# A change to a kernel

A Trainium2 kernel in raw Bass. Each change is traced through the code before it is run; then its result is given, and at the end why.

## The inputs

From the reference program:

~~~python
D_MODEL = 1024
BATCH = 1
SEQ = 1024
DEPTH = 1
DEC_BATCH = 8
DEC_SEQ = 4
PAST_LEN = 4096
PAGE_SIZE = 128
POOL_WINDOWS = (2, 4, 8, 16)
N_POOL_GROUPS = len(POOL_WINDOWS)
POOL_WIDTH = D_MODEL // 2
POOL_GROUP = POOL_WIDTH // N_POOL_GROUPS
POOL_HIST = max(POOL_WINDOWS) - 1
ATTN_GROUPS = ((128, 1), (512, 4), (2048, 16))
N_ATTN_GROUPS = len(ATTN_GROUPS)
HEAD_DIM = 64
HEADS_PER_GROUP = D_MODEL // 256
GROUP_WIDTH = HEADS_PER_GROUP * HEAD_DIM
ROPE_THETA = 10000.0
QB = 128
D_FF = 11 * D_MODEL // 4
CONV_W = 3
RMS_EPS = 1e-6
GATE_OFF = POOL_WIDTH + 3 * N_ATTN_GROUPS * GROUP_WIDTH
IN_WIDTH = GATE_OFF + 2 * D_MODEL
kernel_name = 'hybrid_pool_dilated_attn_convffn_step'
_drawn_inputs = setup_inputs
def setup_inputs(seed: int = 0) -> dict:
    key = jax.random.key(seed)
    ks = iter(jax.random.split(key, 32))
    def nrm(shape, scale):
        return scale * jax.random.normal(next(ks), shape, jnp.float32)
    wb = [min(w, PAST_LEN) for w, _ in ATTN_GROUPS]
    kvs = (DEPTH, DEC_BATCH)
    hd = (HEADS_PER_GROUP, HEAD_DIM)
    return {
        'x_prompt': nrm((BATCH, SEQ, D_MODEL), 1.0),
        'x_sample': nrm((DEC_BATCH, DEC_SEQ, D_MODEL), 1.0),
        'state_pool': nrm((DEPTH, DEC_BATCH, POOL_HIST, POOL_WIDTH), 1.0),
        'cache_k_w128': nrm(kvs + (wb[0],) + hd, 1.0),
        'cache_v_w128': nrm(kvs + (wb[0],) + hd, 1.0),
        'cache_k_w512': nrm(kvs + (wb[1],) + hd, 1.0),
        'cache_v_w512': nrm(kvs + (wb[1],) + hd, 1.0),
        'cache_k_w2048': nrm(kvs + (wb[2],) + hd, 1.0),
        'cache_v_w2048': nrm(kvs + (wb[2],) + hd, 1.0),
        'state_ffn_conv': nrm((DEPTH, DEC_BATCH, CONV_W - 1, 2 * D_FF), 1.0),
        'norm_mix_pre': 1.0 + nrm((DEPTH, D_MODEL), 0.05),
        'norm_mix_post': 1.0 + nrm((DEPTH, D_MODEL), 0.05),
        'norm_ffn_pre': 1.0 + nrm((DEPTH, D_MODEL), 0.05),
        'norm_ffn_post': 1.0 + nrm((DEPTH, D_MODEL), 0.05),
        'w_in': nrm((DEPTH, D_MODEL, IN_WIDTH), D_MODEL ** -0.5),
        'b_gate': nrm((DEPTH, 2 * D_MODEL), 0.1),
        'pool_w': nrm((DEPTH, N_POOL_GROUPS, POOL_GROUP, POOL_GROUP), POOL_GROUP ** -0.5),
        'pool_scale': 1.0 + nrm((DEPTH, POOL_WIDTH), 0.1),
        'w_branch_pool': nrm((DEPTH, POOL_WIDTH, D_MODEL), POOL_WIDTH ** -0.5),
        'w_branch_attn': nrm((DEPTH, GROUP_WIDTH, D_MODEL), GROUP_WIDTH ** -0.5),
        'w_out': nrm((DEPTH, D_MODEL, D_MODEL), D_MODEL ** -0.5),
        'ffn_w_up': nrm((DEPTH, D_MODEL, 2 * D_FF), D_MODEL ** -0.5),
        'ffn_conv_w': nrm((DEPTH, CONV_W, 2 * D_FF), CONV_W ** -0.5),
        'ffn_conv_b': nrm((DEPTH, 2 * D_FF), 0.02),
        'ffn_w_down': nrm((DEPTH, D_FF, D_MODEL), D_FF ** -0.5),
    }
def setup_inputs(seed=0):
    import zlib
    import numpy as np
    out = dict(_drawn_inputs(seed))
    spreads = {}
    factors = {'ffn_conv_b': 3.542}
    for name, (base, spread) in spreads.items():
        noise = np.random.default_rng([zlib.crc32(name.encode()), seed]).standard_normal(out[name].shape)
        drawn = base * np.exp(spread * noise) if base else spread * noise
        out[name] = __import__('jax').numpy.asarray(drawn.astype(out[name].dtype))
    for name, factor in factors.items():
        out[name] = (out[name] * factor).astype(out[name].dtype)
    return out
~~~

## The kernel

This version passes the check below. Parts that the changes do not touch are left out, as marked.

~~~python
from contextlib import ExitStack
import numpy as np
import concourse.bass as bass
from concourse import mybir
F32 = mybir.dt.float32
F32R = mybir.dt.float32r
ALU = mybir.AluOpType
ACT = mybir.ActivationFunctionType
AX_X = mybir.AxisListType.X
P = 128
D = 1024
KC = D // P
# ... lines 13 to 15 left out
T = TP + TS
# ... lines 17 to 30 left out
NTILE = 9
# ... lines 32 to 37 left out
U0 = NG * 8
# ... lines 39 to 47 left out
def constants():
# ... lines 49 to 52 left out
    both = np.concatenate([cos, -sin, sin], axis=1)
# ... lines 54 to 65 left out
    cnt = np.ones((P, 4, 16), np.float32)
# ... lines 67 to 69 left out
def build(nc, io):
    ctx = ExitStack()
    with ctx:
# ... lines 73 to 75 left out
        def at(offset):
            place = [base + offset]
            def sb(name, shape, dt=F32):
                t = nc.alloc_sbuf_tensor_at(name, shape, dt, offset=place[0])
                place[0] += -(-4 * int(np.prod(shape[1:])) // 64) * 64
                assert place[0] <= nc.sbuf_usable_end, name
                return t
            sb.end = lambda: place[0] - base
            return sb
# ... lines 85 to 94 left out
        rstd = sb("rstd", [P, 2, NTILE])
# ... lines 96 to 108 left out
        assert sb.end() == PNAT + 4 * D
# ... lines 110 to 123 left out
        xnat = sb("xnat", [P, NTILE, D])
# ... lines 125 to 140 left out
        sb = at(W_END)
        xr = [sb(f"xr{s}", [P, D]) for s in range(4)]
        hn = [sb(f"hn{s}", [P, D]) for s in range(2)]
        par_a = sb("par_a", [NPAR_A, P])
        par_b = sb("par_b", [NPAR_B, P])
        assert sb.end() <= ROPE
        Y = X_END
        sb = at(Y)
        poolT_hi = sb("poolT_hi", [P, 4, T], F32R)
        poolT_lo = sb("poolT_lo", [P, 4, T], F32R)
        Z = sb.end()
        merged = sb("merged", [P, KC, T])
        SPT = sb.end()
        sPT = sb("sPT", [P, NG, P])
        SPT_END = sb.end()
        sct = sb("sct", [P, NG, P])
        srow = sb("srow", [P, NG, 3, DH])
        snew = sb("snew", [P, NT, 2, DH])
        smp = [at(SAT_END)("smp0", [P, HK, 2 * TS], F32R), sb("smp1", [P, HK, 2 * TS], F32R)]
        assert QKV_END <= Z
        sb, sb_ = at(PNAT), at(SPT)
        vnat = [sb(f"vnat{s}", [P, GW]) for s in range(3)] + [sb_("vnat3", [P, GW])]
        assert sb.end() <= SAT_END and sb_.end() <= SPT_END
        sb = at(Z)
        vr = [sb(f"vr{s}", [P, GW]) for s in range(10)]
        QKT = sb.end()
        qkT = [sb(f"qkT{s}", [P, 4, P]) for s in range(3)]
        PM = sb.end()
        Pm = sb("Pm", [P, NH, 2 * P])
        PTm = sb("PTm", [P, NH, 2 * P])
        mask = sb("mask", [P, 3 * P])
        negm = sb("negm", [P, NH])
        ost = [sb(f"ost{s}", [P, OW]) for s in range(4)]
# ... lines 174 to 179 stand in the diff
        S_ = sb("S_", [P, NK])
        P_ = sb("P_", [P, NK])
        sq = sb("sq", [P, NT + 2, DH])
        sb = at(Y)
        sga = [sb(f"sga{s}", [P, T]) for s in range(2)]
        ba_stage = sb("ba_stage", [P, 2, D])
        ba_hi = sb("ba_hi", [P, 2, D], F32R)
        ba_lo = sb("ba_lo", [P, 2, D], F32R)
        assert sb.end() <= Z
        EW = 16 + TP + NB * 20
        sb = at(V)
        pext = sb("pext", [P, EW])
        psum_a = sb("psum_a", [P, EW])
        psum_b = sb("psum_b", [P, EW])
        zp = sb("zp", [P, T])
        zp_hi = sb("zp_hi", [P, T], F32R)
        zp_lo = sb("zp_lo", [P, T], F32R)
        pw_stage = sb("pw_stage", [P, 4, P])
        pw_hi = sb("pw_hi", [P, 4, P], F32R)
        pw_lo = sb("pw_lo", [P, 4, P], F32R)
        phist = sb("phist", [NB * HIST, PW])
        ptail = sb("ptail", [P, 4, HIST + TS])
        assert sb.end() <= Y
        sb = at(V)
        sg = sb("sg", [P, T])
        ct = sb("ct", [P, NG, OW])
        vt = [sb(f"vt{g}", [P, 1 if g == 0 else NT, GW]) for g in range(NG)]
        cnum = sb("cnum", [P, NG, GW])
        an = sb("an", [P, NTILE - 1, GW])
        cmx = sb("cmx", [P, NH])
        cd = sb("cd", [P, NG, NH])
        ce = sb("ce", [P, NG, NH])
        cwt = sb("cwt", [P, NG, NH])
# ... lines 213 to 217 left out
        wo_stage = [sb(f"wo_stage{k}", [P, D]) for k in range(4)]
        assert sb.end() <= Y
        BA_STAGE = Y + 2 * 4 * T
        wo_stage += [at(o)(f"wo_stage{4 + i}", [P, D]) for i, o in enumerate((BA_STAGE, BA_STAGE + 4 * D, TW, TW + 4 * D))]
        sb = at(HT)
        wo_hi = sb("wo_hi", [P, KC, D], F32R)
        wo_lo = sb("wo_lo", [P, KC, D], F32R)
# ... lines 225 to 227 left out
        mg_lo = at(Z)("mg_lo", [P, KC, T], F32R)
        row = at(PNAT)("row", [P, D])
        sb = at(Z + 4 * KC * T)
        gpost = sb("gpost", [P, D])
        gb2 = sb("gb2", [P, D])
        h2_hi, h2_f = at(Z)("h2_hi", [P, KC, T], F32R), at(Z)("h2_f", [P, KC, T])
# ... lines 234 to 236 left out
        xb = [at(XB + 4 * D * i)(f"xb{i}", [P, D]) for i in range(4)]
# ... lines 238 to 246 left out
        wd_hi = [sb("wd_hi0", [P, D], F32R), at(HT + 4 * HK * HALF)("wd_hi1", [P, D], F32R)]
        wd_lo = [sb("wd_lo0", [P, D], F32R), at(HT + 4 * HK * HALF + 4 * D)("wd_lo1", [P, D], F32R)]
# ... lines 249 to 252 left out
        wd_stage = [at(TW + 4 * D * i)(f"wd_stage{i}", [P, D]) for i in range(2)]
# ... lines 254 to 261 left out
        ws_sum = [at(XB + 4 * D + 4 * HK * P * i)(f"ws_sum{i}", [P, HK, P]) for i in range(4)]
        sb = at(XB + 3 * 4 * D)
# ... lines 264 to 267 left out
        sb = at(Z + 4 * KC * T)
# ... lines 269 to 273 left out
        for i, sb in ((2, at(Y)), (3, at(Z))):
            wd_stage.append(sb(f"wd_stage{i}", [P, D]))
            wd_hi.append(sb(f"wd_hi{i}", [P, D], F32R))
            wd_lo.append(sb(f"wd_lo{i}", [P, D], F32R))
# ... lines 278 to 280 left out
            assert sb.end() in (Y + 4 * HK * T, Z + 4 * HK * T)
        sb, sb_ = at(Y + 4 * HK * T), at(Z + 4 * HK * T)
        gfin = sb("gfin", [P, D])
        ytmp = [sb(f"ytmp{i}", [P, D]) for i in range(3)]
        fjunk = sb_("fjunk", [P, D])
        fsum = sb_("fsum", [TS, D])
# ... lines 287 to 289 left out
        PS = ctx.enter_context(nc.psum_tensor("PS", [P, 8, 512], F32))
# ... lines 291 to 295 left out
        x2s = nc.dram_tensor("x2s", (T, D), F32, kind="Internal").ap()
        xp, xs = io["x_prompt"][0], io["x_sample"].rearrange("b t d -> (b t) d")
        w_in = io["w_in"][0].rearrange("(k p) n -> p k n", p=P)
        w_bp = io["w_branch_pool"][0].rearrange("(k p) n -> p k n", p=P)
        w_ba = io["w_branch_attn"][0].rearrange("(k p) n -> p k n", p=P)
        w_out = io["w_out"][0].rearrange("(k p) n -> p k n", p=P)
        w_up = io["ffn_w_up"][0].rearrange("(k p) n -> p k n", p=P)
        w_dn = io["ffn_w_down"][0].rearrange("(k p) n -> k p n", p=P)
        yp, ys = io["y_prompt"][0], io["y_sample"].rearrange("b t d -> (b t) d")
        caches = [(io[f"cache_k_w{w}"][0].rearrange("b w h d -> b w (h d)"),
                   io[f"cache_v_w{w}"][0].rearrange("b w h d -> b w (h d)")) for w, _ in WINDOWS]
        outs = {(n, g, s): io[f"{n}{WINDOWS[g][0]}_{s}"][0].rearrange("b w h d -> b w (h d)")
# ... lines 308 to 340 left out
        pool_set = sem("pool_set")
# ... lines 342 to 347 left out
        gain_in = sem("gain_in")
# ... lines 349 to 351 left out
        hn_ready = [sem(f"hn_ready{n}") for n in range(2)]
        ht_turned = [sem(f"ht_turned{n}") for n in range(2)]
# ... lines 354 to 430 left out
        o_ss = sem("o_ss")
# ... lines 432 to 459 left out
        t_step, t_hi_done, t_lo_done, x2_out = a_scored, a_pT_lo, a_pv, a_pT
# ... lines 461 to 470 left out
        def _(sp):
# ... lines 472 to 475 left out
            def load_xr(n):
                if n >= 4:
                    sp.wait_ge(hn_ready[0], n - 3)
                if n < 8:
                    sp.dma_start(xr[n % 4][:, :], xp[n * P:n * P + P]).then_inc(xr_in[n % 4], 16)
                else:
                    sp.dma_start(xr[0][0:OWN, :], xp[LAST:TP]).then_inc(xr_in[0], 16)
                    sp.dma_start(xr[0][OWN:P, :], xs).then_inc(xr_in[0], 16)
# ... lines 484 to 507 left out
            sp.dma_start(rope[:, :, :], io["c_rope"]).then_inc(rope_in, 16)
# ... lines 509 to 516 left out
            def load_item(g, b):
# ... lines 518 to 522 left out
                sp.dma_start(qb[n % 2][:, :, :], zs[g, b * NT:b * NT + NT, 0:GW].partition_broadcast(P))\
# ... lines 524 to 571 left out
            sp.dma_start(pw_stage[:, :, :], io["pool_w"][0].rearrange("g c d -> c g d")).then_inc(phist_in, 16)
            sp.dma_start(phist[:, :], io["state_pool"][0].rearrange("b i c -> (b i) c")).then_inc(phist_in, 16)
# ... lines 574 to 596 left out
            def load_ga(i):
                for a in range(2):
                    c0 = GATE + D + (2 * i + a) * P
# ... lines 600 to 606 left out
            sp.dma_start(gpost[:, :], io["norm_mix_post"][0].partition_broadcast(P)).then_inc(gain_in, 16)
            sp.dma_start(gb2[:, :], io["norm_ffn_pre"][0].partition_broadcast(P)).then_inc(gain_in, 16)
# ... lines 609 to 622 left out
            ch = io["state_ffn_conv"][0].rearrange("b i (a f p) -> (b i) f a p", a=2, p=P)
# ... lines 624 to 641 left out
            for i, n in enumerate(ORDER):
# ... lines 643 to 646 left out
                if i + 4 < NTILE:
                    sp.wait_ge(hn_ready[1], i + 1)
                    load_x(i + 4)
            sp.wait_ge(pool_set, 2)
# ... lines 651 to 659 left out
            shift(io["pool_s"][0, :, 0:HIST - NT, :], io["state_pool"][0, :, NT:HIST, :])
# ... lines 661 to 681 left out
            sp.wait_ge(p_done, 7 * FC - 1 + U0)
            load_down(3)
            sp.wait_ge(p_done, 7 * FC + U0)
            sp.dma_start(gfin[:, :], io["norm_ffn_post"][0].partition_broadcast(P)).then_inc(gain_in, 16)
            def store_y(i):
                n = DOWN_ORDER[i]
                sp.wait_ge(y_ready, i + 1)
                dst, part = (ys, slice(0, TS)) if n == 8 else (yp[n * P:n * P + P], slice(0, P))
                sp.dma_start(dst, ytmp[i % 3][part, :]).then_inc(y_out[i % 3], 16)
            for q in range(NWD, len(DOWN)):
                load_down(q)
                if q == 8:
                    for i in range(2):
                        sp.wait_ge(act_out[i], 16 * (FC // 2))
                    for i in range(2):
                        rows = x2s[i * TP // 2:(i + 1) * TP // 2, :].rearrange("(n p) d -> p n d", p=P)
                        sp.dma_start(xnat[:, 4 * i:4 * i + 4, :], rows).then_inc(x_in[i], 16)
                    sp.dma_start(xnat[0:TS, 8, :], x2s[TP:T, :]).then_inc(x_in[2], 16)
                if q % FC == 8 and q > FC:
                    for x in range(3):
                        store_y(3 * (q // FC - 1) + x)
            for n in range(6, NTILE):
                store_y(n)
            for s in range(3):
                sp.wait_ge(y_out[s], 16 * 3)
            for s in range(3):
                sp.wait_ge(zr_out[s], zr_stored(2 * NTILE + 6 + s))
            sp.wait_ge(v_out, 16)
            for s in range(4):
                sp.wait_ge(vn_out[s], vn_stored(2, NU))
            sp.wait_ge(state_out, 16 * N_STATE)
            sp.wait_ge(cache_out, 16 * N_CACHE)
# ... lines 714 to 721 stand in the diff
                             (par_a[20:20 + 2 * FC, :], io["ffn_conv_b"][0].rearrange("(j p) -> j p", p=P)),
                             (par_a[20 + 2 * FC:NPAR_A, :], io["ffn_conv_w"][0, 2].rearrange("(j p) -> j p", p=P)),
                             (par_b[:, :], io["ffn_conv_w"][0, 0:2].rearrange("a (j p) -> (a j) p", p=P))):
                pool.dma_start(dst, src).then_inc(const_in, 16)
            def store_v(g, u):
                if u < NU:
                    pool.wait_ge(v_ready, g * NU + u + 1)
                else:
                    pool.wait_ge(s_step, 2 * g + 2)
                if u == NU:
                    pool.dma_start(zs[g, :, 2 * GW:QKV], vsm[0:TS, :]).then_inc(zsm_out, 16)
                elif g == 0:
                    pool.dma_start(outs["v", 0, "p"][0], vr[u][:, :]).then_inc(v_out, 16)
                else:
                    pool.dma_start(zv[g - 1, u * P:u * P + P, :], vnat[u % 4][:, :]).then_inc(vn_out[u % 4], 16)
                    if g == 2 or u >= 4:
                        r0 = u * P if g == 2 else (u - 4) * P
                        pool.dma_start(outs["v", g, "p"][0, r0:r0 + P, :], vnat[u % 4][:, :]).then_inc(vn_out[u % 4], 16)
            def store_qk(g, j):
                pool.wait_ge(rope_done, g * NTILE + j + 1)
                if j == 0:
                    pool.dma_start(zs[g, :, 0:2 * GW], zr[0][0:TS, :]).then_inc(zsm_out, 16)
                else:
                    pool.dma_start(keep_rows(outs["k", g, "p"][0], g, j - 1), zr[j % 3][:, GW:2 * GW]).then_inc(zr_out[j % 3], 16)
            def store_attn(g, u):
                n = g * NU + u
                pool.wait_ge(a_out, n + 1)
                pool.dma_start(rows_of(os_[g], g, u), ost[n % 4][:, :]).then_inc(ost_out[n % 4], 16)
            def sample_product(g, b):
                n = g * NB + b
                pool.wait_ge(sk_in[n % 2], 32 * (n // 2 + 1))
                k = kt[n % 2][:, 0:1, :].to_broadcast([P, NT, GW]) if g == 0 else kt[n % 2][:, :, :]
# ... lines 754 to 779 left out
            state(io["pool_p"][0, 0], pnat[0:HIST, :])
            for b in range(NB):
                state(io["pool_s"][0, b, HIST - NT:HIST, :], pnat[HIST + NT * b:HIST + NT * (b + 1), :])
# ... lines 783 to 798 left out
            def second_half(i):
                n = ORDER[i]
                a, b = max(n * P - HALF, 0), n * P + tile_of(n)[1] - HALF
                pool.wait_ge(t_step, U0 + 2 * HALF_TILES.index(i) + 2)
                pool.tensor_tensor(t_sum[3][:, :, a:b], t_sum[2][:, :, a:b], h1[:, 0:HK, a:b], ALU.subtract)
                pool.tensor_tensor(t_sum[4][:, :, a:b], h1[:, HK:KC, a:b], t_sum[2][:, :, a:b], ALU.subtract).then_inc(t_sums, 1)
            def low_t(count, n, b):
                pool.wait_ge(t_hi_done, U0 + count)
                pool.tensor_tensor(t_lo[n][:, :, b * BH:(b + 1) * BH], t_sum[n][:, :, b * BH:(b + 1) * BH],
                                   t_hi[n][:, :, b * BH:(b + 1) * BH].bitcast(F32), ALU.subtract).then_inc(t_sums, 1)
            for i in HALF_TILES[:3]:
                second_half(i)
            pool.wait_ge(x2_out, 16 * 7 + U0)
            pool.wait_ge(hn_ready[1], 7)
            sums(0)
            pool.wait_ge(o_mm, 9 + 2)
            pool.memset(chist[:, :, :], 0.0).then_inc(pool_set, 1)
            low_t(1, 2, 0)
            cp = io["conv_p"][0, 0].rearrange("i (a f p) -> i f a p", a=2, p=P)
            cs = io["conv_s"][0].rearrange("b i (a f p) -> (b i) f a p", a=2, p=P)
            def store(i, x, more=True):
                f = i * 2 + x
                pool.wait_ge(act_ready, f + 1)
                pool.dma_start(acts[bass.ds(f * P, P), :], cact[x][:, :]).then_inc(act_out[x], 16)
                if more:
                    sums(f + 2)
                pool.wait_ge(cnat_done, f + 1)
                pool.dma_start(cp[:, bass.ds(f, 1)].rearrange("r o a p -> r (o a) p"), cnat[0:2, :, :]).then_inc(cnat_out, 16)
                pool.dma_start(cs[:, bass.ds(f, 1)].rearrange("r o a p -> r (o a) p"), cnat[2:2 + 2 * NB, :, :])\
                    .then_inc(cnat_out, 16)
            sums(1)
            with pool.Fori(0, FC // 2 - 1) as i:
                for x in range(2):
                    store(i, x)
            for x in range(2):
                store(FC // 2 - 1, x, False)
        @block.tensor
# ... lines 836 to 843 stand in the diff
                pe.wait_ge(hn_ready[u], n + 1)
                pe.wait_ge(ht_done[u], n + 1)
                for c in range(KC):
                    last = pe.transpose(PS[:, bank + c // 4, (c % 4) * P:(c % 4 + 1) * P],
                                        tiles[s][:, c * P:(c + 1) * P], ident[:, :])
                last.then_inc(ht_turned[u], 1)
            def sample_rows(bank, w_hi, w_lo, width, k):
                passes = (((2 * TS, smp[k // HK][:, k % HK, :], w_hi), (TS, smp[k // HK][:, k % HK, 0:TS], w_lo)))
                for i, (rows, x, w) in enumerate(passes if k < KC - 1 else passes[::-1]):
                    last = pe.matmul(PS[0:rows, bank, 0:width], x, w[:, k, :], start=(k == 0 and i == 0), stop=(k == KC - 1 and i == 1))
                return last
            def v_slot(g, n):
                bank = n % 2
                if n >= 2:
                    pe.wait_ge(v_ready, g * NU + n - 1)
                else:
                    need(pe, rope_done, g * NTILE - 1 + n)
                if g == 0:
                    pe.wait_ge(ht_done[0], n + 1 + 2)
                for k in range(KC):
                    if n == 0:
                        pe.wait_ge(qw_lo, g * 16 + k + 1)
                    if n == NU:
                        last = sample_rows(bank, wv_hi, wv_lo, GW, k)
                        continue
                    for i, (x, w) in enumerate(((hT_hi, wv_hi), (hT_hi, wv_lo), (hT_lo, wv_hi))):
                        last = pe.matmul(PS[:, bank, 0:GW], tokens(x, 0, n, k), w[:, k, :],
                                         start=(k == 0 and i == 0), stop=(k == KC - 1 and i == 2))
                last.then_inc(v_done, 1)
            def qk_slot(g, j):
                bank = (j + 1) % 2
                if j >= 2:
# ... lines 876 to 1104 left out
            def turn_out(i):
                rows, bank = tile_of(ORDER[i])[1], 6 if i == 8 else 4 + 2 * (i % 2)
                pe.wait_ge(hn_ready[1], i + 1)
# ... lines 1108 to 1111 left out
                last.then_inc(ht_turned[1], 1)
# ... lines 1113 to 1182 left out
            for G in range(3):
                tiles = [(3 * G + x, (3 * G + x) % 4, x * P) for x in range(3)]
# ... lines 1185 to 1198 left out
                for f in range(FC - LATE):
                    pe.wait_ge(wd_lo_done, G * FC + f + 1)
                    for n, pair, t0 in [tiles[1], tiles[2], tiles[0]] if G == 0 else tiles:
                        if f == 0 and n == 0:
                            pe.wait_ge(c_out, 7 * FC + U0)
                        if f == 0 and n == 3:
                            pe.wait_ge(cnat_done, FC)
                        if f == 0 and n >= 4:
                            pe.wait_ge(f_free, n - 3)
                        mm = part(f, n, pair, t0)
                    mm.then_inc(wd_used, 1)
                    if G == 0 and f == 2:
                        turn_tails(FC - 1)
                late = [tiles[DOWN_ORDER[3 * G + x] - 3 * G] for x in range(3)]
                for x, (n, pair, t0) in enumerate(late):
                    for f in range(FC - LATE, FC):
                        pe.wait_ge(wd_lo_done, G * FC + f + 1)
                        mm = part(f, n, pair, t0)
                        if x == 2:
                            mm.then_inc(wd_used, 1)
                        elif f == FC - 1:
                            mm.then_inc(f_mm, 1)
        @block.scalar
        def _(act):
            def credit(s, n):
                act.nop().then_inc(s, n)
            credit(ss_done, 1)
            credit(sig_done, 1)
            def split_turned(u, n):
                t0, c0 = (TP, OWN) if n == 8 else (n * P, 0)
                bank = 2 + 2 * u + 2 * (n % 2)
                act.wait_ge(ht_turned[u], n + 1 + 2)
                act.activation(hT_hi[:, :, t0:t0 + P - c0],
                               PS[:, bank:bank + 2, :].rearrange("p b (c t) -> p (b c) t", t=P)[:, :, c0:P],
                               ACT.Copy).then_inc(ht_hi[u], 1)
                if n == 8:
                    for h in range(2):
# ... lines 1236 to 1242 stand in the diff
                act.wait_ge(xr_in[n % 4], 16 * (n // 4 + 1 + (n == 8)))
                act.wait_ge(ss_done, n + 1)
                act.activation(junk[:, :], xr[n % 4][:, :], ACT.Square, accum_out=ss[:, 0, n:n + 1]).then_inc(ss_done, 1)
                act.wait_ge(ss_done, n + 2)
                act.activation(rms[:, 0, n:n + 1], ss[:, 0, n:n + 1], ACT.Sqrt, bias=eps[:, 0:1], scale=1.0 / D)\
                   .then_inc(rms_done[0], 1)
            def split_qw(g, part, k):
                width, dst = ((GW, wv_hi), (2 * GW, wqk_hi))[part]
                act.wait_ge(qw_in[k % 4], g * 64 + 16 * (2 * part + k // 4 + 1))
                if k == 0:
                    need(act, (v_done, qk_done)[part], g * NTILE)
                act.activation(dst[:, k, :], qw_stage[k % 4][:, 0:width], ACT.Copy).then_inc(qw_hi, 1)
            def copy_v(g, n):
                if n == NU:
                    return
                act.wait_ge(v_done, g * NTILE + n + 1)
                if g:
                    need(act, vn_out[n % 4], vn_stored(g, n))
                act.activation((vnat[n % 4] if g else vr[n])[:, :], PS[:, n % 2, 0:GW], ACT.Copy).then_inc(v_ready, 1)
            def copy_turned(g, u):
                act.wait_ge(a_turned, g * NU + u + 1)
                act.activation(qkT[u % 3][:, :, :].rearrange("p c t -> p (c t)"), PS[:, 6 if g == 2 else 2, :],
                               ACT.Copy).then_inc(a_qkT, 1)
            def exps(g, u):
                n = g * NU + u
                lo = 0 if has_prev(g, u) else P
                act.wait_ge(a_negm, n + 1)
                for h in range(NH):
                    last = act.activation(Pm[:, h, lo:2 * P], Pm[:, h, lo:2 * P], ACT.Exp,
                                          bias=negm[:, h:h + 1], scale=SCALE,
                                          accum_out=ost[n % 4][:, GW + NH + h:GW + NH + h + 1])
                last.then_inc(a_exp, 1)
            def probs_out(g, u):
                n = g * NU + u
                b0 = 0 if has_prev(g, u) else 1
                act.wait_ge(a_pT, n + 1)
                need(act, a_pv, n)
                if g == 2:
                    act.activation(PTm[:, :, P:2 * P], PS[:, 5, :].rearrange("p (h k) -> p h k", h=NH), ACT.Copy).then_inc(a_pT_lo, 1)
                else:
                    act.activation(PTm[:, 0:2, b0 * P:2 * P], PS[:, 5, :].rearrange("p (h k) -> p h k", h=2)[:, :, b0 * P:2 * P],
                                   ACT.Copy).then_inc(a_pT_lo, 1)
            def beat(g, j):
                if 0 <= j - 4 < NU:
                    probs_out(g, j - 4)
                if 0 <= j - 2 < NU:
                    copy_turned(g, j - 2)
                if 0 <= j - 3 < NU:
                    exps(g, j - 3)
# ... lines 1292 to 1297 stand in the diff
                split_qw(0, 0, k)
            square(2)
            split_turned(0, 1)
            for n in range(NTILE):
                if n + 3 < NTILE:
                    square(n + 3)
                if n + 2 < NTILE:
                    split_turned(0, n + 2)
                if n < KC:
                    split_qw(0, 1, n)
                copy_v(0, n)
            act.wait_ge(par_turned, 1)
            act.activation(cols[:, :], PS[:, 6, 0:NPAR_A + NPAR_B], ACT.Copy).then_inc(par_done, 1)
            def split_tw(pair, s, kc):
                act.wait_ge(tw_in[s], pair * 16 + 16)
                act.wait_ge(tp_done[s], pair)
                act.activation(tw_hi[s][:, 0:kc, :], tw_stage[s][:, 0:kc, :], ACT.Copy).then_inc(tw_hi_done, 1)
            def pool_ext(m):
                s = m % 2
                act.wait_ge(tp_done[s], m // 2 + 1)
                act.wait_ge(pool_hist_t, 1)
                if m:
                    act.wait_ge(p_zp, m)
                act.activation(pext[:, 16:16 + 2 * BW], PS[:, 3 * s:3 * s + 2, 0:BW], ACT.Copy)
                act.activation(pext[:, 16 + 2 * BW:16 + TP], PS[:, 3 * s + 2, 0:BW - TS], ACT.Copy)
                act.activation(pext[:, 16 + TP:EW].rearrange("p (b t) -> p b t", t=20)[:, :, 16:20],
                               PS[:, 3 * s + 2, BW - TS:BW].rearrange("p (b t) -> p b t", t=NT), ACT.Copy)
                act.activation(pext[:, 16 + TP:EW].rearrange("p (b t) -> p b t", t=20)[:, :, 1:16],
                               PS[:, 6, m * P:m * P + NB * HIST].rearrange("p (b t) -> p b t", t=HIST), ACT.Copy)
                act.activation(ptail[:, m, :], PS[:, 3 * s + 2, BW - TS - HIST:BW], ACT.Copy).then_inc(p_ext, 1)
            def pool_hi(m):
                act.wait_ge(p_zp, m + 1)
                if m:
                    act.wait_ge(p_mm, m)
                act.activation(zp_hi[:, :], zp[:, :], ACT.Copy).then_inc(p_hi, 1)
            def pool_scaled(m):
# ... lines 1334 to 1340 left out
                act.activation(poolT_hi[:, m, :], PS[:, bank:bank + 3, 0:BW], ACT.Copy,
# ... lines 1342 to 1362 left out
            act.activation(pw_hi[:, :, :], pw_stage[:, :, :], ACT.Copy).then_inc(pw_split, 1)
            act.wait_ge(s_negm, 1)
            act.activation(P_[:, :], S_[:, :], ACT.Exp, bias=snm[:, 0:1], scale=SCALE, accum_out=sden[:, 0:1]).then_inc(s_exp, 1)
            for m in range(4):
# ... lines 1367 to 1371 left out
                if m == 0:
                    act.wait_ge(s_turned, 2)
                    act.activation(sPT[:, :, :].rearrange("p g k -> p (g k)"), PS[:, 7, 0:NG * P], ACT.Copy).then_inc(s_pT_out, 1)
            pool_scaled(3)
            act.wait_ge(pool_hist_t, 2)
            act.activation(pnat[:, :], PS[0:HIST + TS, 7, :], ACT.Copy).then_inc(p_nat, 1)
# ... lines 1378 to 1396 left out
            def attn_turned(i):
                act.wait_ge(c_turned, i + 1)
                act.activation(attnT_hi[:, :, 2 * i * P:2 * (i + 1) * P].rearrange("p c (x t) -> p c x t", x=2),
                               PS[:, 7, :].rearrange("p (x c t) -> p c x t", x=2, c=2), ACT.Copy).then_inc(c_hi, 1)
            def split_wo(k):
# ... lines 1402 to 1405 left out
                act.activation(wo_hi[:, k, :], wo_stage[k][:, :], ACT.Copy).then_inc(wo_hi_done, 1)
# ... lines 1407 to 1415 left out
            act.activation(ba_hi[:, :, :], ba_stage[:, :, :], ACT.Copy).then_inc(ba_split, 1)
            attn_turned(3)
            act.wait_ge(c_turned, 4 + 1)
            act.activation(attnT_hi[:, :, TP:T], PS[:, 7, 0:2 * TS].rearrange("p (c t) -> p c t", c=2), ACT.Copy).then_inc(c_hi, 1)
            for j in range(1, KC):
# ... lines 1421 to 1423 left out
                if j == KC - 2:
                    act.wait_ge(tp_done[0], PAIR_UP)
                    act.wait_ge(sum_done, KC - 2)
                    act.activation(mg_first[:, 0:KC - 2, :], merged[:, 0:KC - 2, 0:P], ACT.Copy).then_inc(mg_hi_done, 1)
            for k in range(KC):
                split_wo(k)
            def split_merged(i):
                t0, rows = tile_of(ORDER[i])
                act.wait_ge(o_mm, i + 1)
                act.activation(mg_hi[i % 2][:, :, 0:rows], merged[:, :, t0:t0 + rows], ACT.Copy).then_inc(mg_hi_done, 1)
            def post_norm(i):
# ... lines 1435 to 1439 left out
                else:
                    act.wait_ge(ht_turned[1], i + 2)
                act.activation(row[0:rows, :], PS[0:rows, 2 * (i % 2):2 * (i % 2) + 2, :].rearrange("p b n -> p (b n)"), ACT.Square,
                               accum_out=pss[0:rows, 0, n:n + 1]).then_inc(o_ss, 1)
                act.wait_ge(o_ss, i + 1)
                act.activation(prms[0:rows, 0, n:n + 1], pss[0:rows, 0, n:n + 1], ACT.Sqrt, bias=eps[0:rows, 0:1],
                               scale=1.0 / D).then_inc(o_rms, 1)
            def pre_norm(i):
# ... lines 1448 to 1452 left out
                act.activation(rms[0:rows, 1, n:n + 1], ss[0:rows, 1, n:n + 1], ACT.Sqrt, bias=eps[0:rows, 0:1],
                               scale=1.0 / D).then_inc(rms_done[1], 1)
            def out_turned(i):
# ... lines 1456 to 1458 left out
                act.wait_ge(ht_turned[1], i + 1 + 2)
                both = PS[:, bank:bank + 2, :].rearrange("p b (c t) -> p (b c) t", t=P)
                if front:
                    act.activation(h1[:, :, t0:t0 + front], both[:, :, 0:front], ACT.Copy)
                    act.activation(h2_hi[:, 0:HK, t0:t0 + front], both[:, 0:HK, 0:front], ACT.Copy)
                act.activation(h2_hi[:, HK:KC, t0:t0 + rows], both[:, HK:KC, 0:rows], ACT.Copy).then_inc(ht_hi[1], 1)
            def split_weights(q, slot, src):
                if not isinstance(q, int) or q >= 4:
                    act.wait_ge(p_done, q + (U0 - 3))
                act.activation(wr_hi[slot][:, :, :], src, ACT.Copy).then_inc(w_hi, 1)
# ... lines 1469 to 1474 left out
            def split_t(n, b):
                act.activation(t_hi[n][:, :, b * BH:(b + 1) * BH], t_sum[n][:, :, b * BH:(b + 1) * BH], ACT.Copy).then_inc(t_hi_done, 1)
            act.wait_ge(sum_done, KC)
            act.activation(mg_first[:, KC - 2:KC, :], merged[:, KC - 2:KC, 0:P], ACT.Copy).then_inc(mg_hi_done, 1)
# ... lines 1479 to 1498 left out
            act.activation(p1[:, :, :], PS[:, 2:4, 0:BH], ACT.Copy).then_inc(u_out, 1)
# ... lines 1500 to 1507 left out
            def split_down(q):
# ... lines 1509 to 1513 left out
                act.activation(wd_hi[slot][:, :], wd_stage[slot][:, :], ACT.Copy)
                act.activation(as_hi[slot][:, 0:wide], as_stage[slot][:, 0:wide], ACT.Copy).then_inc(wd_hi_done, 1)
# ... lines 1516 to 1522 left out
            def tails(f):
                act.wait_ge(ctail_t, f)
                for a in range(2):
                    act.activation(ctail[a][:, 0:2], cext[a][:, TP:TP + 2], ACT.Copy)
                    act.activation(ctail[a][:, 2:2 + 2 * NB].rearrange("p (b t) -> p b t", t=2),
                                   cext[a][:, 2 + TP:CW_].rearrange("p (b t) -> p b t", t=6)[:, :, 4:6], ACT.Copy).then_inc(ctail_done, 1)
# ... lines 1529 to 1532 left out
            def tails_out(f):
                act.wait_ge(ctail_t, f + 1)
                act.wait_ge(cnat_out, f * 32)
                act.activation(cnat[:, :, :].rearrange("p a c -> p (a c)"), PS[0:2 + 2 * NB, 7, 0:2 * P], ACT.Copy).then_inc(cnat_done, 1)
            def up(f, r, first=False, last=False):
                if not first:
# ... lines 1539 to 1542 left out
                    act.activation(p1[:, :, :], PS[:, 2:4, 0:BH], ACT.Copy).then_inc(u_out, 1)
# ... lines 1544 to 1574 left out
            for G in range(3):
                for q in range(max(G * FC + 2, 4), min((G + 1) * FC + 2, len(DOWN))):
                    split_down(q)
                for x in range(3):
                    i = 3 * G + x
                    n = DOWN_ORDER[i]
                    pair = n % 4
                    rows = tile_of(n)[1]
                    src = PS[0:rows, 2 * pair:2 * pair + 2, :].rearrange("p b n -> p (b n)")
                    if n == 8:
                        act.wait_ge(t_step, U0 + 12)
                        src = fsum[:, :]
                    elif x < 2:
                        act.wait_ge(f_mm, 2 * G + x + 1)
                    else:
                        act.wait_ge(wd_used, (G + 1) * FC)
                    act.activation(fjunk[0:rows, :], src, ACT.Square, accum_out=pss[0:rows, 1, n:n + 1]).then_inc(o_ss, 1)
                    act.wait_ge(o_ss, 9 + i + 1)
                    act.activation(prms[0:rows, 1, n:n + 1], pss[0:rows, 1, n:n + 1], ACT.Sqrt, bias=eps[0:rows, 0:1],
                                   scale=1.0 / D).then_inc(o_rms, 1)
        @block.vector
        def _(dve):
            def credit(s, n):
                dve.nop().then_inc(s, n)
            credit(ht_done[0], 2)
            credit(ht_done[1], 2)
            credit(tw_lo_done, 2)
            credit(c_lo, 1)
            credit(merge_done, 1)
            credit(c_done, 1)
            credit(o_x2, 2)
            def reciprocals(u, part, lo, hi):
                dve.wait_ge(rms_done[u], part)
                dve.reciprocal(rstd[:, u, lo:hi], rms[:, u, lo:hi]).then_inc(rstd_done[u], 1)
# ... lines 1609 to 1615 stand in the diff
                dve.wait_ge(ht_hi[u], n + 3 if n == 8 else n + 1)
                bank = 2 + 2 * u + 2 * (n % 2)
                last = dve.tensor_tensor(hT_lo[:, :, t0:t0 + P - c0],
                                  PS[:, bank:bank + 2, :].rearrange("p b (c t) -> p (b c) t", t=P)[:, :, c0:P],
                                  hT_hi[:, :, t0:t0 + P - c0].bitcast(F32), ALU.subtract)
                if n == 8:
                    for h in range(2):
                        last = dve.tensor_tensor(smp[h][:, :, TS:2 * TS], PS[:, bank + h, :].rearrange("p (c t) -> p c t", t=P)[:, :, c0:P],
                                                 smp[h][:, :, 0:TS].bitcast(F32), ALU.subtract)
                last.then_inc(ht_done[u], 1)
            def norm(n):
                reciprocals(0, n + 1, n, n + 1)
                scale(0, n, hn, gb)
            def low_qw(g, part, k):
                width, hi, lo = ((GW, wv_hi, wv_lo), (2 * GW, wqk_hi, wqk_lo))[part]
                dve.wait_ge(qw_hi, g * 16 + 8 * part + k + 1)
                dve.tensor_tensor(lo[:, k, :], qw_stage[k % 4][:, 0:width], hi[:, k, :].bitcast(F32),
                                  ALU.subtract).then_inc(qw_lo, 1)
            def rotate(g, j):
                slot, bank, row = g * NTILE + j, (j + 1) % 2, g * NU + j - 1 if j else NG * NU
                z = PS[:, bank, :]
                dve.wait_ge(qk_done, slot + 1)
                if j >= 3:
                    need(dve, a_turned, g * NU + j - 3)
                elif g:
                    dve.wait_ge(a_turned, (g - 1) * NU + j + 6)
                if j == 3:
                    dve.wait_ge(zsm_out, 32 * (g + 1))
                need(dve, zr_out[j % 3], zr_stored(slot - 3))
                need(dve, rope_done, slot)
                rows = P if j else 2 * TS
                z, t1, t2 = z[0:rows], rt1[0:rows, :], rt2[0:rows, :]
                dve.tensor_tensor(t1.rearrange("p (h c) -> p h c", c=32), z.rearrange("p (h c) -> p h c", c=32),
# ... lines 1649 to 1714 left out
            dve.wait_ge(gain_in, 16)
# ... lines 1716 to 1732 left out
            dve.wait_ge(ht_turned[0], 9 + 2)
# ... lines 1734 to 1934 left out
            def renorm(i):
# ... lines 1936 to 1938 left out
                dve.reciprocal(rstd[0:rows, 1, n:n + 1], rms[0:rows, 1, n:n + 1]).then_inc(rstd_done[1], 1)
                dve.wait_ge(rstd_done[1], i + 1)
                dve.scalar_tensor_tensor(row[0:rows, :], xb[i % 4][0:rows, :], rstd[0:rows, 1, n:n + 1], gb2[0:rows, :],
                                         ALU.mult, ALU.mult).then_inc(hn_ready[1], 1)
            steps = [0]
            def out_turned(i):
# ... lines 1945 to 1955 left out
                dve.tensor_tensor(t_sum[1][:, :, a:b], y12, h1[:, 0:HK, a:b], ALU.subtract).then_inc(t_step, 1)
# ... lines 1957 to 1960 left out
                dve.wait_ge(t_step, steps[0] + U0 + 1)
                dve.tensor_tensor(t_sum[2][:, :, a:b], y22, t_sum[1][:, :, a:b], ALU.subtract).then_inc(t_step, 1)
                dve.wait_ge(t_step, steps[0] + U0 + 2)
# ... lines 1964 to 1976 left out
            def second_half(i):
                n = ORDER[i]
                a, b = max(n * P - HALF, 0), n * P + tile_of(n)[1] - HALF
                dve.wait_ge(t_step, U0 + 2 * HALF_TILES.index(i) + 2)
# ... lines 1981 to 1983 left out
            dve.wait_ge(gain_in, 48)
# ... lines 1985 to 2009 left out
            dve.wait_ge(pool_set, 2)
# ... lines 2011 to 2109 left out
                    low_down(0)
                c22(f)
                if not last:
                    low_weights(f * 7 + 9, (7 * r + 9) % 4, ws_sum[1][:, :, :])
            up(0, 0, first=True)
            dve.wait_ge(x2_out, 16 * NTILE + U0)
            with dve.Fori(0, (FC - 2) // 4) as i:
                for r in range(1, 5):
                    up(i * 4 + r, r % 4, pair=(i * 2 + (r - 1) // 2, (r - 1) % 2))
            up(FC - 1, (FC - 1) % 4, last=True, pair=(FC // 2 - 1, 0))
            low_down(1)
            c12(FC - 1)
            near(FC - 1, 1)
            low_down(2)
            far(FC - 1, 1)
            near(FC - 1, 0)
            low_down(3)
            far(FC - 1, 0)
            gated_up(FC // 2 - 1, 1)
            dve.wait_ge(gain_in, 64)
            for G in range(3):
                for q in range(max(G * FC + 2, 4), min((G + 1) * FC + 2, len(DOWN))):
                    low_down(q)
                for x in range(3):
                    i = 3 * G + x
                    n = DOWN_ORDER[i]
                    pair = n % 4
                    rows = tile_of(n)[1]
                    src = PS[0:rows, 2 * pair:2 * pair + 2, :].rearrange("p b n -> p (b n)")
                    if n == 8:
                        dve.wait_ge(f_mm, 2 * G + x + 1)
                        dve.tensor_copy(fsum[:, :], PS[TS:2 * TS, 2 * pair:2 * pair + 2, :].rearrange("p b n -> p (b n)")).then_inc(t_step, 1)
# ... lines 2142 to 2148 stand in the diff
                    dve.wait_ge(o_rms, 9 + i + 1)
                    dve.reciprocal(prstd[0:rows, 1, n:n + 1], prms[0:rows, 1, n:n + 1]).then_inc(f_step, 1)
                    dve.wait_ge(f_step, i + 1)
                    dve.wait_ge(f_free, i + 1)
                    if n % 4 == 0:
                        dve.wait_ge(x_in[n // 4], 16 * (4 if n == 0 else 3))
                    dve.scalar_tensor_tensor(ytmp[x][0:rows, :], ytmp[x][0:rows, :], prstd[0:rows, 1, n:n + 1], xnat[0:rows, n, :],
                                             ALU.mult, ALU.add).then_inc(y_ready, 1)
_OUT = [("y_prompt", (1, TP, D)), ("y_sample", (NB, NT, D)), ("pool_p", (1, 1, HIST, PW)), ("pool_s", (1, NB, HIST, PW))]
for _w, _ in WINDOWS:
    for _n in "kv":
        _OUT += [(f"{_n}{_w}_p", (1, 1, min(_w, TP), NH, DH)), (f"{_n}{_w}_s", (1, NB, _w, NH, DH))]
_OUT += [("conv_p", (1, 1, 2, 2 * F)), ("conv_s", (1, NB, 2, 2 * F))]
def kernel(**inputs):
    import concourse.bacc as bacc
    from concourse.bass_utils import run_bass_kernel_spmd
    nc = bacc.Bacc("TRN2", target_bir_lowering=False, num_devices=1)
    arrays = {name: np.ascontiguousarray(a) for name, a in {**inputs, **constants()}.items()}
    io = {name: nc.dram_tensor(f"in_{name}", a.shape, mybir.dt.from_np(a.dtype), kind="ExternalInput").ap()
          for name, a in arrays.items()}
    io.update({name: nc.dram_tensor(f"out_{name}", shape, F32, kind="ExternalOutput").ap() for name, shape in _OUT})
    build(nc, io)
    r = run_bass_kernel_spmd(nc, [{f"in_{name}": a for name, a in arrays.items()}], core_ids=[0])
    return tuple(r.results[0][f"out_{name}"] for name, _ in _OUT)
~~~

## The check

Each version is built for the chip and then run in the instruction-level simulator with its race detector on. The run must end, and the outputs must be finite and agree with the reference within bounds. A version can fail by a data race, a semaphore race, a deadlock, NaN or inf, wrong values, a read of memory that it has not written, or a refusal by the build. The simulator fills memory that was never written with NaN and refuses most reads of bytes that still belong to an earlier tile. The race detector takes semaphore waits and drains, with what follows from them, as order. Queue order serves between TensorE's matmuls and transposes, except in the row-tile case below; on another engine it does not order a compute instruction's write after an earlier compute instruction's read, whatever the distance. It also counts as data races, when nothing orders them, two engines on one PSUM bank and 32-partition quadrant, reads included; two matmuls from different row tiles of one tiling mode into one bank and quadrant; and two Pool instructions in which different Q7 cores both read or both write the same 16 partitions, the cores being counted from each operand's start partition. A wait on an engine's compute instruction covers its earlier compute instructions. Most reads of SBUF or PSUM bytes last written under another tensor's name are refused, padding included.

## Change 1, to the kernel above

~~~diff
--- before.py
+++ after.py
@@ -174,6 +174,7 @@
         assert sb.end() <= Z + 4 * KC * T
         sb = at(PM)
         gb = sb("gb", [P, D])
+        gb_row, ones = at(Z + 4 * KC * T + 2048)("gb_row", [1, D]), at(Z - 640)("ones", [1, P])
         junk = sb("junk", [P, D])
         NK = NG * P + NT + 2
         sb = at(Z)
@@ -714,8 +715,9 @@
             sp.wait_ge(cnat_out, 32 * FC)
         @block.gpsimd
         def _(pool):
+            pool.memset(ones[:, :], 1.0)
             pool.memset(eps[:, :], EPS).then_inc(pool_set, 1)
-            pool.wait_ge(gain_in, 16)
+            pool.wait_ge(hn_ready[0], 1)
             for dst, src in ((mask[:, :], io["c_mask"].rearrange("p b k -> p (b k)")), (smask[:, :], io["c_smask"]), (count[:, :, :], io["c_count"]),
                              (par_a[0:16, :], io["b_gate"][0].rearrange("(j p) -> j p", p=P)),
                              (par_a[16:20, :], io["pool_scale"][0].rearrange("(j p) -> j p", p=P)),
@@ -836,8 +838,12 @@
         def _(pe):
             def credit(s, n):
                 pe.nop().then_inc(s, n)
-            for s in ht_turned:
-                credit(s, 2)
+            pe.wait_ge(gain_in, 16)
+            pe.wait_ge(pool_set, 1)
+            for b in range(2):
+                spread = pe.matmul(PS[:, 6 + b, :], ones[:, :], gb_row[:, b * 512:(b + 1) * 512], start=True, stop=True)
+            spread.then_inc(ht_turned[0], 2)
+            credit(ht_turned[1], 2)
             credit(s_pv, 3)
             credit(o_mm, 2)
             def turn_tile(u, tiles, n, s, bank):
@@ -1236,7 +1242,7 @@
                         act.activation(smp[h][:, :, 0:TS], PS[:, bank + h, :].rearrange("p (c t) -> p c t", t=P)[:, :, c0:P],
                                        ACT.Copy).then_inc(ht_hi[u], 1)
             act.dma_start(ident[:, :], io["c_ident"]).then_inc(ident_in, 16)
-            act.dma_start(gb[:, :], io["norm_mix_pre"][0].partition_broadcast(P)).then_inc(gain_in, 16)
+            act.dma_start(gb_row[:, :], io["norm_mix_pre"][0:1, :]).then_inc(gain_in, 16)
             act.wait_ge(pool_set, 1)
             act.activation(rms[:, 0, 0:1], eps[:, 0:1], ACT.Sqrt)
             def square(n):
@@ -1292,6 +1298,8 @@
             square(0)
             for k in range(4):
                 split_qw(0, 0, k)
+            act.wait_ge(hn_ready[0], 1)
+            act.activation(gb[:, :], PS[:, 6:8, :].rearrange("p b n -> p (b n)"), ACT.Copy)
             square(1)
             split_turned(0, 0)
             for k in range(4, KC):
@@ -1609,7 +1617,8 @@
                 dve.wait_ge(rstd_done[u], part)
             def scale(u, n, tiles, gain):
                 dve.wait_ge(ht_turned[u], n + 1)
-                dve.scalar_tensor_tensor(tiles[n % 2][:, :], xr[n % 4][:, :] if u == 0 else xnat[:, n, :], rstd[:, u, n:n + 1], gain[:, :],
+                factors = PS[:, 6:8, :].rearrange("p b n -> p (b n)") if n == 0 else gain[:, :]
+                dve.scalar_tensor_tensor(tiles[n % 2][:, :], xr[n % 4][:, :] if u == 0 else xnat[:, n, :], rstd[:, u, n:n + 1], factors,
                                          ALU.mult, ALU.mult).then_inc(hn_ready[u], 1)
             def low(u, n):
                 t0, c0 = (TP, OWN) if n == 8 else (n * P, 0)
@@ -2142,7 +2151,10 @@
                         dve.wait_ge(t_step, U0 + 11)
                         dve.tensor_tensor(fsum[:, :], src, fsum[:, :], ALU.add).then_inc(t_step, 1)
                         src = fsum[:, :]
-                    dve.wait_ge(o_ss, 9 + i + 1)
+                    if n < 8:
+                        dve.wait_ge(o_ss, 9 + i + 1)
+                    else:
+                        dve.wait_ge(t_step, U0 + 12)
                     if G:
                         dve.wait_ge(y_out[x], 16 * G)
                     dve.tensor_tensor(ytmp[x][0:rows, :], src, gfin[0:rows, :], ALU.mult).then_inc(f_free, 1)
~~~

### Trace

1. The hunks in order.
 - Allocation: `gb_row` [1,D] at Z+4·KC·T+2048 and `ones` [1,P] at Z-640.
 - Pool: memset of `ones` before `eps`; the constant loads now wait on `hn_ready[0]` ≥ 1 instead of `gain_in` ≥ 16.
 - TensorE: waits on `gain_in` and `pool_set`, two matmuls into banks 6 and 7, the second adding 2 to `ht_turned[0]`. The nop credit stays for `ht_turned[1]`.
 - ScalarE DMA: fills `gb_row` instead of `gb`.
 - ScalarE: after `split_qw(0, 0, 3)`, waits `hn_ready[0]` ≥ 1 and copies banks 6 and 7 to `gb`.
 - VectorE `scale`: tile 0 takes its gains from PSUM.
 - Final stage: tile 8 waits `t_step` ≥ U0+12 instead of `o_ss`.

2. Space for `gb_row`. T = 1024+32 = 1056, so Z+4·KC·T = Z+33792 = SPT. From SPT: `sPT` 0..1536, `sct` 1536..3072, `srow` 3·3·64·4 = 2304 to 5376, `snew` 2048 to 7424, `smp1` 4·64·4 = 1024 to 8448. `gb_row` takes 2048..6144 on partition 0, inside this already allocated stretch. It overlaps `sct`, `srow` and `snew`, but neither `smp1` nor `vnat3` (SPT..SPT+1024).
 Are the three overlapped tensors written before the matmuls read `gb_row`? They belong to the sample attention, which works from q, k and v rows. Those rows need qk and v matmuls, issued after the spread on TensorE. Their writing lines are left out; by that dependence the overwrite comes later, and their own first writes renew the name before their reads.

3. Space for `ones`: 512 bytes at Z-640..Z-128. `poolT_lo` covers it later (4·1056·4 = 16896 bytes, two tensors, ending exactly at Z) and is written long after the spread. `assert QKV_END <= Z` permits a QKV tensor there. The QKV list is left out, so whether an early-loaded stage lies in those bytes is unseen. `gb_row` is above Z and cannot meet QKV tensors bounded by that assert. `ones` is the unprinted exposure.

4. Who fills the operands? `pool.memset(ones...)` precedes the `eps` memset that increments `pool_set`; TensorE's wait of 1 covers the earlier Pool instruction. Both memsets start at partition 0, so Q7 core ownership agrees. `gb_row` comes from `norm_mix_pre[0:1, :]`, shape [1,1024], complete at `gain_in` 16. Later `gain_in` increments come with `gpost`, `gb2` and `gfin`, far into the kernel. Written names equal read names.

5. Matmul legality: stationary `ones` [1,128] F32, moving [1,512] F32, output 128 partitions × 512 fp32 = one 2 KiB bank, SBUF to PSUM. K=1 with both operands at partition 0. Each is a `start=True, stop=True` group alone in its bank, so stale bits are cleared. Product 1.0·g gives g on every partition, the old broadcast.

6. Semaphore count. Before: two credits, then +1 per tile. Now +2 on the second matmul, then +1 per tile. `split_turned(0, 0)` waits 3: 2 plus tile 0. Tile 8 waits 11, unchanged. `scale` waits n+1: tile 0 needs 1, tile 1 needs 2, both met by the spread; tile 2 needs 3, tile 0's turn. Every increment is TensorE's in issue order. Since the semaphore now sits on a matmul, the wait of 1 proves banks 6 and 7 are complete, the first matmul included.

7. VectorE at n=0: inputs `xr[0]` (SBUF), `factors` (PSUM, 1024 elements over two banks), pointer scalar `rstd` (SBUF). The Trainium skill's PSUM page permits one tensor input from PSUM; there is exactly one. Output `hn[0]` is SBUF. Is `scale` called with u=1 and n=0, picking bank 6 wrongly? The second norm is `renorm`, which uses `gb2` directly; `norm` calls `scale(0, n, hn, gb)`.

8. ScalarE's copy reads banks 6 and 7 after `hn_ready[0]` ≥ 1, hence after VectorE finished with them: no two-reader collision. It writes `gb` (PM..PM+4096); `junk` begins at PM+4096, clear of it. `gb` is first read at n=1. `reciprocals(0, 2, ...)` waits `rms_done[0]` ≥ 2, incremented by `square(1)`'s Sqrt, which is after the copy on ScalarE. That wait covers the copy. `Pm`, which shares the bytes, is written only in attention.

9. Can TensorE overwrite banks 6 or 7 before that copy ends? Turned tiles at u=0 use banks 2–3 and 4–5; v and qk slots use 0 and 1. Parameter transposes go to bank 6, and their TensorE site is left out. ScalarE consumes them only after the tile loop. Any TensorE work after tile 2's turn has seen `ht_done[0]` ≥ 3, meaning `low(0, 0)`, which waited on `ht_hi[0]` from `split_turned(0, 0)`, later than the copy. Likewise `v_slot(0, 0)` waits `ht_done[0]` ≥ 3. A parameter turn after either is ordered.

10. Deadlock? ScalarE's wait needs tile 0's `scale`, which needs `rms_done[0]` = 1 (from `square(0)`, issued earlier), `gain_in` (ScalarE's own DMA, issued first) and `ht_turned[0]` from TensorE, which needs only Pool's first memsets and that DMA. `xr[0]` loads without a wait. ScalarE's first four `split_qw` wait on loads only. VectorE's printed order starts with `gain_in`; `low_qw` for k<4 would be served too. Pool's later wait has the same source, and its constants are first consumed after. The TensorE credits to `s_pv` and `o_mm` come a little later, for late consumers. No cycle.

11. Did Pool's old `gain_in` wait protect bytes? Its loads now start after `hn_ready[0]` = 1, which itself follows VectorE's `gain_in` wait and the spread. The new wait is stronger, and also puts any constant load after the reads of `ones` and `gb_row`.

12. Final hunk. For n=8, `src` is `fsum` in SBUF on both engines. VectorE's copy makes `t_step` U0+11, its add makes U0+12, and the new wait makes the add visible before the multiply reads it. ScalarE also only reads `fsum`, from U0+12. Two SBUF readers do not conflict, and no bank is read by ScalarE for that tile. `prms` is still guarded by `o_rms` ≥ 9+i+1, which follows that tile's `o_ss`. `ytmp[x]` keeps its `y_out` wait.
 Does an earlier `f_free` hurt? For n=8 VectorE's own PSUM reads are done by U0+12, so freeing is honest. Tiles below 8 keep `o_ss`, the bank exclusion. `fsum` is not rewritten.

13. Weighing: no printed line yields a race, a wrong count or a cycle. The riskiest new access is the ScalarE read of banks 6 and 7 into `gb`, closed on one side by `act.wait_ge(hn_ready[0], 1)` and on the other by `square(1)`'s `rms_done` increment. What remains open is the left-out occupant of Z-640 and the site of the parameter transposes. The forecast is a pass.

Verdict before the run: it passes the check (chance of passing: 80 in 100).

### Result

The version passed the check. It also gave the right result on a Trainium2 chip.

## Why change 1 passed

A near version failed with a data race:

~~~text
PsumBankConflict: PSUM bank conflict (core 0): Activation READ(PS) and the earlier DVE READ(PS) both use PSUM bank 6, partitions 0-31, and nothing orders them: the earlier instruction is DVE instruction #2 and engine Activation is only synchronized with DVE instructions through #0.
[cut]
~~~

From that version to this one:

~~~diff
--- before.py
+++ after.py
@@ -1299,5 +1299,5 @@
             for k in range(4):
                 split_qw(0, 0, k)
-            act.wait_ge(ht_turned[0], 2)
+            act.wait_ge(hn_ready[0], 1)
             act.activation(gb[:, :], PS[:, 6:8, :].rearrange("p b n -> p (b n)"), ACT.Copy)
             square(1)
~~~

The weakest place is the pair of readers of banks 6 and 7. The spread matmuls fill them once. For tile 0, `scale` reads them on VectorE as `factors`, and ScalarE copies them to `gb`. The PSUM page of the Trainium skill says that two different engines on one bank and 32-partition quadrant collide, reads included, and the check counts this as a data race. Both engines must therefore be ordered although neither writes the banks.

`act.wait_ge(hn_ready[0], 1)` gives that order. The first increment of `hn_ready[0]` sits on VectorE's `scalar_tensor_tensor` for tile 0, so the copy starts after that read is complete.

The near version waited `ht_turned[0]` ≥ 2. The spread alone meets that, so it orders ScalarE behind TensorE's write and says nothing about VectorE. The message names an Activation read and an earlier DVE read of bank 6, partitions 0-31, with Activation synchronized with DVE only through #0. It does not print the lines; DVE #2 is likely the tile 0 `scale`.

On the other side, VectorE first reads `gb` for tile 1, after `reciprocals` waits `rms_done[0]` ≥ 2. `square(1)` makes that increment after the copy on ScalarE, so the wait covers the copy.

The trace in hindsight. The forecast was right. Step 8 decided it: it ordered ScalarE's copy after VectorE's read by `hn_ready[0]` ≥ 1, and the first read of `gb` after the copy by `rms_done[0]` ≥ 2. Recounted: `gb_row` at 2048..6144 above SPT, `sct` from 1536, `snew` ending at 7424, `ht_turned[0]` at 3 for tile 0's turn and 11 for tile 8, `ht_done[0]` at 3 after `low(0, 0)`. Steps 2, 3, 9 and 10 rested partly on left-out lines: the sample attention writes, the occupant of Z-640, the parameter transposes and the first use of the constants. The pass settles these for the simulator's check, and the chip run gave the right result.

To carry over. When a change makes a second engine read what one TensorE write left in a PSUM bank and 32-partition quadrant, and another engine also reads it there, check that the two readers are ordered, as by a wait of the later one that covers the earlier one's completion; waits of both on that TensorE write alone leave a read against read bank collision.
